# A change to a kernel

A Trainium2 kernel in raw Bass. Each change is traced through the code before it is run; then its result is given, and at the end why.

## The inputs

From the reference program:

~~~python
D_MODEL = 1024
BATCH = 1
SEQ = 256
DEPTH = 1
DEC_BATCH = 1
DEC_SEQ = 1024
PAST_LEN = 128
N_META = 16
RWKV_HEADS = 8
RWKV_HEAD_DIM = 64
RWKV_WIDTH = RWKV_HEADS * RWKV_HEAD_DIM
DIFF_HEADS = 4
DIFF_QK_DIM = 64
DIFF_V_DIM = 2 * DIFF_QK_DIM
DIFF_WIDTH = DIFF_HEADS * DIFF_V_DIM
MIX_WIDTH = RWKV_WIDTH + DIFF_WIDTH
DIFF_QK_WIDTH = DIFF_HEADS * 2 * DIFF_QK_DIM
IN_WIDTH = 3 * RWKV_WIDTH + 2 * DIFF_QK_WIDTH + DIFF_WIDTH
DECAY_LORA = 64
AAA_LORA = 64
GATE_LORA = 160
CONV_WIDTH = 3
ROPE_THETA = 500000.0
ROPE_DIMS = DIFF_QK_DIM // 4
D_FF = -(-8 * D_MODEL // (3 * 256)) * 256
Q_BLOCK = 128
NORM_EPS = 1e-6
GN_EPS = 64e-5
DECAY_SCALE = math.exp(-0.5)
kernel_name = "hymba_rwkv7_diffattn_encoder"
~~~

The reference program's inputs, by name, type and shape:

~~~text
x_prompt: float32 [1, 256, 1024]
x_sample: float32 [1, 1024, 1024]
meta_tokens: float32 [16, 1024]
ln1_g: float32 [1, 1024]
w_in: float32 [1, 1024, 3072]
conv_rkv: float32 [1, 3, 1536]
mix_w: float32 [1, 2, 1024]
mix_a: float32 [1, 2, 1024]
mix_g: float32 [1, 1024]
decay_w0: float32 [1, 2, 512]
decay_w1: float32 [1, 2, 1024, 64]
decay_w2: float32 [1, 2, 64, 512]
aaa_a0: float32 [1, 2, 512]
aaa_a1: float32 [1, 2, 1024, 64]
aaa_a2: float32 [1, 2, 64, 512]
gate_g1: float32 [1, 1024, 160]
gate_g2: float32 [1, 160, 512]
k_k: float32 [1, 512]
k_a: float32 [1, 512]
r_k: float32 [1, 8, 64]
lnx_g: float32 [1, 512]
lnx_b: float32 [1, 512]
q_norm_g: float32 [1, 64]
k_norm_g: float32 [1, 64]
diff_lambdas: float32 [1, 4, 64]
subln_g: float32 [1, 128]
w_out: float32 [1, 1024, 1024]
ln2_g: float32 [1, 1024]
w_gate: float32 [1, 1024, 2816]
w_up: float32 [1, 1024, 2816]
w_down: float32 [1, 2816, 1024]
~~~

## The kernel

This version passes the check below. Parts that the changes do not touch are left out, as marked.

~~~python
import math
from contextlib import ExitStack
import numpy as np
import concourse.bass as bass
from concourse import mybir
from concourse.alu_op_type import AluOpType as ALU
F32 = mybir.dt.float32
F32R = mybir.dt.float32r
ACT = mybir.ActivationFunctionType
AX_X = mybir.AxisListType.X
ds = bass.ds
P = 128
D = 1024
META = 16
LEN_A, LEN_B = META + 256, META + 1024
TOK = LEN_A + LEN_B
KT = D // P
CUTS = (0, 512, 1024, TOK)
TN = len(CUTS) - 1
OUT_TILES = 10
SPLIT = 5
HALF = SPLIT * P
CH = 64
CH_A, CH_B = -(-LEN_A // CH), -(-LEN_B // CH)
CHUNKS = CH_A + CH_B
PAD_B = CH_A * CH
PTOK = CHUNKS * CH
TT = -(-TOK // P)
RW = 512
FT = RW // P
HEADS = 4
HD = 64
FF = 2816
FFT = FF // P
# ... lines 35 to 37 left out
BLK = 32
GS = 4
NG = -(-CHUNKS // GS)
UNITS = GS * 2 * FT
EACH = 2 * FT
# ... lines 43 to 57 left out
    row = np.arange(P)
# ... lines 59 to 76 left out
        before = s[:, None] < t[None, :] if d == 0 else s[:, None] > t[None, :]
# ... lines 78 to 98 left out
    keep = np.ones((P, 2, CHUNKS), np.float32)
# ... lines 100 to 111 left out
PRIMED = 2
class Ctx(ExitStack):
    def __init__(self, nc, stage):
        super().__init__()
        self.nc, self.stage, self.sems = nc, stage, []
    def sb(self, name, shape, dtype=F32):
        return self.enter_context(self.nc.sbuf_tensor(f"{self.stage}_{name}", list(shape), dtype))
    def ps(self, name, shape=(P, 512)):
        return self.enter_context(self.nc.psum_tensor(f"{self.stage}_{name}", list(shape), F32))
    def far(self, name, shape, dtype=F32):
        return self.enter_context(self.nc.sbuf_tensor(f"{self.stage}_{name}", list(shape), dtype, side="right"))
    def sem(self, name):
        self.sems.append(self.nc.alloc_semaphore(name=f"{self.stage}_{name}"))
        return self.sems[-1]
    def lend(self, sems):
        self.sems = [own for own in self.sems if all(own is not sem for sem in sems)]
# ... lines 128 to 131 left out
        self.sems = []
    def prime(self, eng, done=()):
        done = dict(done)
        for i, sem in enumerate(self.sems):
# ... lines 136 to 138 left out
class Chain:
    def __init__(self, eng, sem, base=0):
        self.eng, self.sem, self.base, self.n = eng, sem, base, 0
    def __call__(self, ins):
        self.n += 1
        ins.then_inc(self.sem, 1)
        self.eng.wait_ge(self.sem, PRIMED + self.base + self.n)
def wide(ap, axis, shape):
    return ap.unsqueeze(axis).to_broadcast(list(shape))
def cut(t, lo, n):
    return t[:, lo:lo + n]
def token_sums(nc, out, squares, head):
    for w in range(TT):
        last = nc.tensor.matmul(out[:, w * head.shape[1]:(w + 1) * head.shape[1]], squares[:, w * P:(w + 1) * P], head,
                                start=True, stop=True)
# ... lines 154 to 157 left out
        last = nc.tensor.matmul(out[:, w * P:w * P + tn], values[:, w * P:(w + 1) * P], ident[:, 0:tn],
                                start=True, stop=True)
# ... lines 160 to 162 left out
def three_pass(nc, out, lhsT, rhs, start, stop, onto_kept=False):
    (lh, ll), (rh, rl) = lhsT, rhs
    nc.tensor.matmul(out, ll, rh, start=start, stop=False, skip_group_check=onto_kept)
    nc.tensor.matmul(out, lh, rl, start=False, stop=False, skip_group_check=onto_kept)
    return nc.tensor.matmul(out, lh, rh, start=False, stop=stop, skip_group_check=onto_kept)
RANGES = ((0, CH_A, 0, LEN_A), (17, CHUNKS, LEN_A + 12 * CH, LEN_B - 12 * CH), (CH_A, 11, LEN_A, 6 * CH), (11, 17, LEN_A + 6 * CH, 6 * CH))
def norm_project_prep(nc, g):
    MT = 3072 // P
# ... lines 171 to 175 left out
    BANKS, LATER_BANKS, CHANGE = 4, 3, PIECES // 2
# ... lines 177 to 184 left out
    finished = {last_piece(p): p for p in range(MT)}
# ... lines 186 to 189 left out
    NU = len(UNITS_OF)
# ... lines 191 to 202 left out
        w = [[c.sb(f"w{s}{part}", (P, KT, P), F32R) for part in ("high", "rest")] for s in range(2)]
        raw = [c.sb(f"raw{s}", (P, TOK)) for s in range(2)]
# ... lines 205 to 222 left out
        tot, st = late.sb("tot", (P, 2, 512 // CH)), late.sb("st", (P, 2, 2 * 512 // P))
        sx = [late.sb(f"sx{d}", (P, 512 // CH, 4, CH)) for d in range(2)]
        with Ctx(nc, "parts") as parts:
            g.nh, g.nl = (parts.sb(n, (P, KT, TT * P), F32R) for n in ("nh", "nl"))
# ... lines 227 to 229 left out
        acc = [c.ps(f"acc{s}") for s in range(BANKS)]
        gate_ps, quarter_ps = c.ps("gate"), c.ps("quarter")
        pair_ps = [c.ps(f"pair{d}") for d in range(2)]
        tp = [gate_ps, quarter_ps]
        psw, psa, pss, psb, psq = acc[3], gate_ps, quarter_ps, pair_ps[0], pair_ps[1]
        ident, heads, head_sum, keep = g.ident, g.heads, g.head_sum, g.keep_sb
        w_in, stored = ([c.sem(f"{n}{s}") for s in range(2)] for n in ("w_in", "stored"))
        done, copied, conved, chain, cut_high, cut_rest = (c.sem(n) for n in ("done", "copied", "conved", "chain", "cut_high", "cut_rest"))
        squared, averaged, rooted, inverted = (c.sem(n) for n in ("squared", "averaged", "rooted", "inverted"))
        scaled, turned, taken, high, rest = (c.sem(n) for n in ("scaled", "turned", "taken", "high", "rest"))
# ... lines 240 to 242 left out
        whole, neared, weighted, mixed_s, used = (c.sem(n) for n in ("whole", "neared", "weighted", "mixed_s", "used"))
# ... lines 244 to 247 left out
        k_squared, sums, floored, k_rooted, k_inverted, in_rows, spreads, normed = (
            c.sem(n) for n in ("k_squared", "sums", "floored", "k_rooted", "k_inverted", "in_rows", "spreads", "normed"))
# ... lines 250 to 290 left out
                def store(p):
                    if p < CONV:
                        sp.wait_ge(conved, p + 1)
                    else:
                        sp.wait_ge(copied, last_piece(p) + 1)
                    sp.dma_start(g.proj[ORDER[p] * P:(ORDER[p] + 1) * P, :], (mixed if p < CONV else raw)[p % 2][:, :]
                                 ).then_inc(stored[p % 2], 16)
# ... lines 298 to 412 left out
                def turn(t):
                    pe.wait_ge(scaled, t + 1)
                    for b in range(2):
                        if t:
                            pe.wait_ge(taken, 2 * t + b - 1)
                        for kt in range(KT // 2):
                            at = (b * KT // 2 + kt) * P
                            last = nc.tensor.transpose(tp[b][:, kt * P:(kt + 1) * P], x[t][:, at:at + P], ident[:, :])
                        last.then_inc(turned, 1)
# ... lines 422 to 530 left out
                def root(t):
                    act.wait_ge(averaged, t + 1)
                    nc.scalar.activation(rms[:, t:t + 1], mean[:, t:t + 1], ACT.Sqrt).then_inc(rooted, 1)
                def scale(t):
                    act.wait_ge(inverted, t + 1)
                    nc.scalar.activation(x[t], x[t], ACT.Copy, scale=rstd[:, t:t + 1]).then_inc(scaled, 1)
# ... lines 537 to 901 left out
    chained = Chain(pool, chain)
# ... lines 903 to 916 left out
def chunks_and_mix(nc, g):
    LAST, FIRSTS = CHUNKS - 1, CHUNKS // 2
    TILES, PAIRS = FIRSTS, EACH // 2
# ... lines 920 to 929 left out
    PIECES, PU = EACH // 2, 2
    BONUS_AT = (5, 6, 9, 10, 13, 14, 15, 16)
    with Ctx(nc, "ch") as c:
        masks, same, decay, ident = g.masks, g.same, g.decay, g.turner
# ... lines 934 to 938 left out
        kept = c.sb("kept", (P, EACH, CH))
# ... lines 940 to 953 left out
        st, scale = c.sb("st", (P, 2, TILES, EACH)), c.sb("scale", (P, TILES, EACH))
        gated = ops_all[:, 1:3, :, :, :].rearrange("p s u x t -> p (s u x t)")[:, 0:PAIRS * PTOK].rearrange("p (k c t) -> p k c t", k=PAIRS, t=CH)
        z = g.y_first[:, :, :, :].rearrange("p m e t -> p (m e t)").rearrange("p (k c t) -> p k c t", k=PAIRS, t=CH)
        gate = [inner[i // 2][:, i % 2, :] for i in range(4)]
        tp = [*from_state, *to_state]
        floored, rooted, inverted, done_late = (c.sem(n) for n in ("floored", "rooted", "inverted", "done_late"))
        gates, gate_kept, shifted = c.sem("gates"), c.sem("gate_kept"), c.sem("shifted")
        scaled, turned, gated_y, done = c.sem("scaled"), c.sem("turned"), c.sem("gated_y"), c.sem("done")
# ... lines 962 to 968 left out
        CHAN, TOKS = HALVES, HALVES[::-1]
# ... lines 970 to 1119 left out
                def turn(m):
                    pe.wait_ge(scaled, m + 1)
                    if m >= 4:
                        pe.wait_ge(gated_y, m - 3)
                    for k in range(PAIRS):
                        last = nc.tensor.transpose(tp[m % 4][:, k * P:(k + 1) * P], flat(g.y_last[:, m, 2 * k:2 * k + 2, :]), ident[:, :])
                    last.then_inc(turned, 1)
# ... lines 1127 to 1240 left out
                def root(b):
                    lo, hi = BATCHES[b]
                    act.wait_ge(floored, b + 1)
                    nc.scalar.activation(st[:, 1, lo:hi, :], st[:, 0, lo:hi, :], ACT.Sqrt).then_inc(rooted, 1)
# ... lines 1245 to 1368 left out
def solve_and_attention_in(nc, g):
    TILES, BANKS, SLOTS = 2 * HEADS, 3, 3
# ... lines 1371 to 1373 left out
        raw, sq0 = [g.raw_first, c.sb("raw1", (P, TOK))], c.sb("sq0", (P, TOK))
        heads = c.sb("heads", (P, 2 * len(QUADS) * P))
        mean, ident, swap, centre = (g.ahead_small[n] for n in ("part_mean", "ident", "swap", "centre"))
        swapped = c.sb("swapped", (P, 2))
        st = [c.sb(f"st{s}", (P, PTOK8)) for s in range(2)]
# ... lines 1379 to 1390 left out
        psn, banks = c.ps("psn", (P, 3 * 512)), c.ps("banks", (P, BANKS * 512))
        psq, psg = c.ps("psq"), c.ps("psg")
        squared, sums, meaned, rooted, inverted, spreads, roped = (
            c.sem(n) for n in ("squared", "sums", "meaned", "rooted", "inverted", "spreads", "roped"))
        small_in, blanked, swap_made, swap_kept = (
            c.sem(n) for n in ("small_in", "blanked", "swap_made", "swap_kept"))
        sined, cosed, added = (c.sem(n) for n in ("sined", "cosed", "added"))
        heads_turned, heads_copied, v_turned, v_copied = (c.sem(n) for n in ("heads_turned", "heads_copied", "v_turned", "v_copied"))
        loaded, swp_in, v_in, below_stored, v_stored = (
            [c.sem(f"{n}{s}") for s in range(2)] for n in ("loaded", "swp_in", "v_in", "below_stored", "v_stored"))
# ... lines 1401 to 1403 left out
        products, kept, turned = (c.sem(n) for n in ("products", "kept", "turned"))
# ... lines 1405 to 1592 left out
                def root(t):
                    act.wait_ge(inverted, t + 1)
                    if t >= 2:
                        act.wait_ge(spreads, t - 1)
                    nc.scalar.activation(rows[t % 2][:, :], st[t % 2][:, :], ACT.Sqrt).then_inc(rooted, 1)
                def keep(n):
                    grp = n // GS
                    act.wait_ge(products, n + 1)
                    if n % GS == 0 and grp >= 2:
                        act.wait_ge(turned, grp - 1)
                        act.wait_ge(below_stored[grp % 2], 32 * (grp // 2))
                    got = banks[:, n % BANKS * 512:(n % BANKS + 1) * 512].rearrange("p (u t) -> p u t", t=CH)
                    to = slice(n % GS * 2 * FT, (n % GS + 1) * 2 * FT)
                    for q, quad in enumerate(QUADS):
                        lo = q % 2 * BLK
                        nc.scalar.copy(diag[grp % 2][quad, to, :], got[quad, :, lo:lo + BLK])
                    for q in (1, 3):
                        last = nc.scalar.copy(below[grp % 2][QUADS[q], to, :], got[QUADS[q], :, 0:BLK])
                    last.then_inc(kept, 1)
# ... lines 1612 to 1684 left out
def attention(nc, g):
# ... lines 1686 to 1691 left out
    NU = len(units)
# ... lines 1693 to 1696 left out
        ident = c.sb("ident", (P, P))
        pr = [[c.sb(f"pr{s}{x}", (P, LEN_B)) for x in range(2)] for s in range(2)]
        amT = [c.sb(f"amT{s}", (P, 9, P)) for s in range(2)]
        st = [c.sb(f"st{s}", (P, 2, 4)) for s in range(2)]
# ... lines 1701 to 1706 left out
        ident_in, lam_in, chain, lamb = c.sem("ident_in"), c.sem("lam_in"), c.sem("chain"), c.sem("lamb")
# ... lines 1708 to 1710 left out
        turned, act_copied, tail_copied = c.sem("turned"), c.sem("act_copied"), c.sem("tail_copied")
# ... lines 1712 to 1760 left out
                def turn(k, b):
                    ln = units[k][3]
                    if b == 0:
                        pe.wait_ge(diffed, PRIMED + k + 1)
                    if b == 1 and k + 1 < ALL:
                        pe.wait_ge(exped[0], PRIMED + k + 2)
                    for w in tiles_of[k][b]:
                        kn = min(P, ln - w * P)
                        last = nc.tensor.transpose(turned_tile(b, w)[0:kn, :], pr[k % 2][0][:, w * P:w * P + kn], ident[:, :])
                    last.then_inc(turned, 1)
# ... lines 1771 to 1887 left out
def attention_out_and_solve_out(nc, g):
    NU = OUT_TILES
    with Ctx(nc, "as") as c:
# ... lines 1891 to 1895 left out
        PU = UNITS // 2
        PIECES = len(range(0, CHUNKS, GS // 2))
        half = [c.sb(f"half{s}", (P, PU, BLK)) for s in range(2)]
        half_ps, whole_ps = ([c.ps(f"{n}{s}") for s in range(2)] for n in ("half_ps", "whole_ps"))
        turn_ps = c.ps("turn_ps", (P, 3 * 512))
        st = c.sb("st", (P, 3, HEADS, NU))
        ident, sg = c.sb("ident", (P, P)), c.sb("sg", (P, 1))
# ... lines 1903 to 1910 left out
        stored = [c.sem(f"stored{s}") for s in range(2)]
        squared, summed, floored, inverted, rooted, scaled, turned, kept = (
            c.sem(n) for n in ("squared", "summed", "floored", "inverted", "rooted", "scaled", "turned", "kept"))
# ... lines 1914 to 1918 left out
        with nc.Block() as block:
# ... lines 1920 to 1977 left out
                def scale(h):
                    dve.wait_ge(rooted, 1)
                    nc.vector.tensor_tensor(g.o_rows[:, h], g.o_rows[:, h], wide(st[:, 2, h, :], 2, (P, NU, P)), ALU.mult
                                            ).then_inc(scaled, 1)
# ... lines 1982 to 2041 left out
            def _(act):
                def square(h):
                    nc.scalar.activation(sq[h], g.o_rows[:, h], ACT.Square).then_inc(squared, 1)
                def root():
                    act.wait_ge(inverted, 1)
                    nc.scalar.activation(st[:, 2, :, :], st[:, 1, :, :], ACT.Sqrt).then_inc(rooted, 1)
# ... lines 2048 to 2065 left out
                for p in range(HEADS - 1, PIECES):
                    keep_half(p)
                    if p % 2 and 3 <= p < 3 + 2 * HEADS:
# ... lines 2069 to 2086 stand in the diff
        m0_loaded, m0_cut, m0_rest = c.sem("m0_loaded"), c.sem("m0_cut"), c.sem("m0_rest")
        c.sems.append(g.z_stored)
        HK = KT // 2
        FROM_ATTENTION, FROM_Z = slice(HK, KT), slice(0, HK)
# ... lines 2091 to 2095 left out
        m_cut, m_rest = c.sem("m_cut"), c.sem("m_rest")
        loaded = [c.sem(f"loaded{s}") for s in range(2)]
        products = [c.sem(f"products{s}") for s in range(2)]
        added, squared, rooted, scaled = c.sem("added"), c.sem("squared"), c.sem("rooted"), c.sem("scaled")
        chain = [c.sem(f"chain{s}") for s in range(2)]
        turned, taken = c.sem("turned"), c.sem("taken")
        n_high, n_rest = c.sem("n_high"), c.sem("n_rest")
        summed, t3_cut = c.sem("summed"), c.sem("t3_cut")
        t4 = g.spread_h[:, :, :]
        new_first, new_second = (xn[:, n * 512:(n + 1) * 512].rearrange("p (k t) -> p k t", t=P) for n in range(2))
# ... lines 2106 to 2111 stand in the diff
            def _(sp):
# ... lines 2113 to 2123 left out
                sp.dma_start(ident[:, :], g.small_of("ident")).then_inc(weights, 16)
                def load_m(s, t):
                    sp.wait_ge(m_rest, PRIMED + t - 1)
                    sp.dma_start(m[s][:, :, :], g.mix[:, ds(t * P, P)].rearrange("(k p) t -> p k t", p=P)
                                 ).then_inc(m_loaded[s], 16)
                def load_x(s, t, skipped, stores=None):
# ... lines 2130 to 2139 stand in the diff
                load_m0(FROM_Z, m_loaded[0])
# ... lines 2141 to 2145 left out
                with sp.Fori(0, PAIRS - 1) as i:
                    for s in range(2):
                        t = 2 * i + s
# ... lines 2149 to 2160 stand in the diff
            @block.tensor
            def _(pe):
# ... lines 2163 to 2175 left out
                def product(i, s, t):
                    pe.wait_ge(m_rest, PRIMED + t + 1)
                    pe.wait_ge(chain[s], PRIMED + 2 * i)
                    for b in range(2):
                        cols = slice(b * 512, (b + 1) * 512)
# ... lines 2181 to 2184 left out
                def turn(t):
                    pe.wait_ge(scaled, PRIMED + t + 1)
                    pe.wait_ge(taken, PRIMED + t)
                    for k in range(KT):
                        last = nc.tensor.transpose(tp[:, k // 4, (k % 4) * P:(k % 4 + 1) * P],
                                                   xn[:, k * P:(k + 1) * P], ident[:, :])
                    last.then_inc(turned, 1)
                first_product()
                with pe.Fori(0, PAIRS - 1) as i:
                    product(i, 1, 2 * i + 1)
                    turn(2 * i)
                    product(i + 1, 0, 2 * i + 2)
# ... lines 2197 to 2203 stand in the diff
                    act.wait_ge(w_loaded[w], PRIMED + 16)
                    nc.scalar.copy(w_high[weight_at(w)], piece(w)).then_inc(w_cut, 1)
                def cut_m0(ks, loaded_sem, sem):
                    act.wait_ge(loaded_sem, PRIMED + 16)
                    nc.scalar.copy(m_high[0][:, ks, :], m[0][:, ks, :]).then_inc(sem, 1)
# ... lines 2209 to 2212 left out
                def high(t):
                    act.wait_ge(taken, PRIMED + t + 1)
                    nc.scalar.copy(g.nh[:, :, ds(t * P, P)], n2[:, :, ds(t * P, P)]).then_inc(n_high, 1)
                def cut_t3(t):
                    act.wait_ge(summed, PRIMED + SUMS * (t - SPLIT) + 3)
                    at = (t - SPLIT) * P
                    nc.scalar.copy(g.t3[0][:, :, at:at + P], new_first).then_inc(t3_cut, 1)
# ... lines 2220 to 2226 stand in the diff
                for w in range(4):
# ... lines 2228 to 2233 left out
                with act.Fori(0, SPLIT // 2) as i:
# ... lines 2235 to 2239 left out
                    high(2 * i + 1)
# ... lines 2241 to 2251 stand in the diff
                    dve.wait_ge(w_cut, PRIMED + w + 1)
                    nc.vector.tensor_tensor(w_low[weight_at(w)], piece(w), w_high[weight_at(w)].bitcast(F32), ALU.subtract
                                            ).then_inc(w_rest, 1)
                def rest_m0(ks, cut_sem, sem):
# ... lines 2256 to 2258 left out
                def rest_m(s, t):
                    dve.wait_ge(m_cut, PRIMED + t + 1)
                    nc.vector.tensor_tensor(m_low[s][:, :, :], m[s][:, :, :], m_high[s][:, :, :].bitcast(F32), ALU.subtract
                                            ).then_inc(m_rest, 1)
                def rest(t):
                    dve.wait_ge(n_high, PRIMED + t + 1)
# ... lines 2265 to 2292 stand in the diff
                        rest(t)
                def token_sums_of(t):
                    u = t - SPLIT
# ... lines 2296 to 2298 left out
                    dve.wait_ge(taken, PRIMED + t + 1)
                    dve.wait_ge(n_rest, PRIMED + SPLIT)
                    nc.vector.tensor_tensor(first, new_first, first, ALU.subtract).then_inc(summed, 1)
# ... lines 2302 to 2307 stand in the diff
                    dve.wait_ge(t3_cut, PRIMED + u + 1)
                    nc.vector.tensor_tensor(g.t3[1][:, :, at], new_first, g.t3[0][:, :, at].bitcast(F32), ALU.subtract).then_inc(summed, 1)
# ... lines 2310 to 2316 left out
                with dve.Fori(0, SPLIT // 2) as i:
                    tile(i, 0, 2 * i, 0)
                    tile(i, 1, 2 * i + 1, 0)
# ... lines 2320 to 2325 stand in the diff
    P1, P2, P7, P5, P6, P4, P3 = range(7)
# ... lines 2327 to 2333 stand in the diff
    D1, D2, D6, D7, D4, D5, D3 = range(7)
    DOWN = [(p, k) for p in range(7) for k in range(HF)]
    DOWNS = len(DOWN)
# ... lines 2337 to 2339 left out
    KEPT = {(0, P1): 1, (1, P1): 2, (0, P7): 3, (0, P5): 4, (1, P7): 5, (1, P5): 6}
# ... lines 2341 to 2359 stand in the diff
        left_high, left_low = [nh[:, s, :] for s in range(RING)], [nl[:, s, :] for s in range(RING)]
        right_high = [nl[:, 3 + s, 0:512] for s in range(RING)]
        right_low = [nh[:, 6, 0:512], nh[:, 7, 0:512], nl[:, 6, 0:512]]
        tiles_in = lambda flat: [flat[:, t * 512:(t + 1) * 512] for t in range(SPLIT)]
        flat_n2 = n2[:, :, :].rearrange("p k t -> p (k t)")
        rows = [tiles_in(flat_n2[:, s * 2560:(s + 1) * 2560]) for s in range(2)]
# ... lines 2366 to 2376 stand in the diff
        X_CUTS = (0, 4, 8, HF)
# ... lines 2378 to 2384 left out
        raw_in = g.raw_in
# ... lines 2386 to 2403 left out
        QUARTERS = ((0, 0), (1, 0), (1, 1), (0, 1))
        def x_loaded(eng, i, k):
            eng.wait_ge(x_in[i][k // 4], 16)
        with nc.Block() as block:
            @block.sync
            def _(sp):
# ... lines 2410 to 2424 left out
                def load_x(i, n):
                    half, b = i % 2, i // 2
# ... lines 2427 to 2429 left out
                def load_rows(turn):
                    half, b = QUARTERS[turn]
# ... lines 2432 to 2437 left out
                    for t in range(SPLIT):
                        row = (half * SPLIT + t) * P
# ... lines 2440 to 2492 left out
            def _(pe):
# ... lines 2494 to 2510 left out
                def up(q):
# ... lines 2512 to 2521 left out
                    for n in range(2):
                        cols = slice(n * CW, (n + 1) * CW)
                        for k in range(HK):
                            ks = slice(k * P, (k + 1) * P)
# ... lines 2526 to 2555 left out
                def down(i):
# ... lines 2557 to 2561 left out
                    for t in range(SPLIT):
# ... lines 2563 to 2565 left out
                        last = three_pass(nc, bank(p, t), (left_high[s][:, tok], left_low[s][:, tok]), (right_high[s], right_low[s]), begins, ends,
                                          p in (D2, D4, D3))
                        if ends:
# ... lines 2569 to 2575 stand in the diff
            @block.scalar
            def _(act):
                def cut_left(q):
                    j, y, p = UP[q]
                    m = 2 * j + y
                    if p in (P1, P2, P4):
                        act.wait_ge(raw_in[y], PRIMED + 32 * (j + 1))
                    else:
                        act.wait_ge(added, 4 * m + {P7: 1, P6: 2, P5: 3, P3: 4}[p])
                    left_free(act, q)
                    nc.scalar.copy(lefts[:, q % LEFTS, 0, :], raw[:, y, QUARTER[p], :]).then_inc(high, 1)
                def cut_right(to, whole_t):
                    nc.scalar.copy(to[0][:, :, :], whole_t).then_inc(t_high, 1)
# ... lines 2589 to 2600 stand in the diff
                        to = p7_kept
                    else:
                        if y:
                            act.wait_ge(silued, 4 * j + 2)
# ... lines 2605 to 2608 left out
                        to = p5_kept
                    nc.scalar.copy(in_two(to), got(y, p)).then_inc(kept, 1)
                def silu(j, name):
                    if name == "11":
                        product_done(act, j, 0, P2)
# ... lines 2614 to 2619 stand in the diff
                        if j:
                            act.wait_ge(combined, 4 * j)
                            if name != "12":
                                act.wait_ge(h_stored[{"22": 4, "21": 1}[name]], 16 * j)
                        of = {"22": in_two(p5_kept), "21": got(0, P4), "12": got(0, P3)}[name]
                        nc.scalar.activation(in_two(gate[name]), of, ACT.Silu).then_inc(silued, 1)
# ... lines 2626 to 2642 left out
                def keep_down(p):
                    if p == D1:
                        for slot in s_of:
                            act.wait_ge(h_stored[slot], 16 * HF)
                    to = {D1: d1_kept, D7: d7_kept, D5: d5_kept}[p]
# ... lines 2648 to 2657 stand in the diff
                    if q > UPS and DOWN[q - UPS - 1][1] == LAST and DOWN[q - UPS - 1][0] in (D1, D7, D5):
                        keep_down(DOWN[q - UPS - 1][0])
                    if q + AHEAD < UPS:
                        cut_left(q + AHEAD)
                    else:
# ... lines 2663 to 2674 stand in the diff
                tt = nc.vector.tensor_tensor
                def add_left(q):
                    j, y, p = UP[q]
                    part = lambda n: raw[:, y, n, :]
                    m = 2 * j + y
                    if p == P7:
                        dve.wait_ge(raw_in[y], PRIMED + 32 * (j + 1))
                        tt(part(2), part(0), part(2), ALU.subtract).then_inc(added, 1)
                    if p == P5:
                        dve.wait_ge(low, pos[j, y, P7] + 1)
                        tt(part(2), part(3), part(2), ALU.subtract).then_inc(added, 1)
                        dve.wait_ge(added, 4 * m + 2)
                        tt(part(0), part(0), part(2), ALU.add).then_inc(added, 1)
                    if p == P3:
                        dve.wait_ge(added, 4 * m + 3)
                        tt(part(1), part(1), part(2), ALU.subtract).then_inc(added, 1)
                def rest_left(q):
                    j, y, p = UP[q]
                    dve.wait_ge(high, q + 1)
                    tt(lefts[:, q % LEFTS, 1, :], raw[:, y, QUARTER[p], :], lefts[:, q % LEFTS, 0, :].bitcast(F32), ALU.subtract).then_inc(low, 1)
                def rest_right(to, whole_t, turn):
                    dve.wait_ge(t_high, turn)
                    tt(to[1][:, :, :], whole_t, to[0][:, :, :].bitcast(F32), ALU.subtract).then_inc(t_low, 1)
                def onto(j, y, p, name):
                    n = {"22": 1, "21": 2, "12": 3}[name]
                    to = in_two(p5_kept) if name == "22" else got(y, p)
                    if name == "22":
                        dve.wait_ge(kept_sum, 2 * j + y + 1)
# ... lines 2703 to 2709 stand in the diff
                        tt(in_two(gate[name]), to, in_two(gate[name]), ALU.mult).then_inc(multiplied, 1)
                def finished(j, y, p):
                    if p == P2 and y == 1:
                        product_done(dve, j, y, p)
                        dve.wait_ge(silued, 4 * j + 1)
                        tt(in_two(gate["11"]), got(1, P2), in_two(gate["11"]), ALU.mult).then_inc(multiplied, 1)
                    if p == P5:
                        dve.wait_ge(kept, 6 * j + KEPT[y, P5])
                        tt(p5_kept, p7_kept, p5_kept, ALU.add).then_inc(kept_sum, 1)
# ... lines 2719 to 2725 stand in the diff
                    if p == P3:
# ... lines 2727 to 2738 left out
                def add_right(i):
                    p, k = DOWN[i]
                    row = lambda n: x[n][:, k, :]
# ... lines 2742 to 2784 left out
                def last_quarters(part, t):
# ... lines 2786 to 2792 left out
                        tt(rows[0][t], rows[0][t], d7_kept[t], ALU.add).then_inc(out_made, 1)
# ... lines 2794 to 2803 stand in the diff
                    elif i < DOWNS:
                        add_right(i)
                    if 0 < q <= UPS:
# ... lines 2807 to 2813 left out
                    if 0 < q <= UPS and UP[q - 1][1:] == (1, P3):
                        combine(UP[q - 1][0])
# ... lines 2816 to 2823 stand in the diff
        self.x = dram["x"]
# ... lines 2825 to 2838 left out
        self.keep = dram["keep"]
    def lend_ahead(self, nc):
        self.ahead = Ctx(nc, "ahead")
# ... lines 2842 to 2853 left out
def encoder(nc, g):
# ... lines 2855 to 2863 left out
    g.x1 = scratch("x1", (OUT_TILES * P, D))
    g.h = scratch("h", (FFT // 2, P, 7, HALF))
    with Ctx(nc, "all") as whole:
        g.par_sb = whole.sb("par", (P, NPAR))
        with Ctx(nc, "mixer") as mixer:
# ... lines 2869 to 2875 left out
            with Ctx(nc, "first") as first:
# ... lines 2877 to 2881 left out
                    g.at = solve.sb("at", (P, NG, BLK, BLK))
# ... lines 2883 to 2889 left out
                with Ctx(nc, "rows") as rows:
# ... lines 2891 to 2901 left out
# ... lines 2902 to 2913 stand in the diff
# ... lines 2914 to 2957 left out
~~~

## The check

Each version is built for the chip and then run in the instruction-level simulator with its race detector on. The run must end, and the outputs must be finite and agree with the reference within bounds. A version can fail by a data race, a semaphore race, a deadlock, NaN or inf, wrong values, a read of memory that it has not written, or a refusal by the build. The simulator fills memory that was never written with NaN and refuses most reads of bytes that still belong to an earlier tile.

## Change 1, to the kernel above

~~~diff
--- before.py
+++ after.py
@@ -2069,18 +2069,20 @@
                         keep_head(p // 2 - 1)
 def out_project(nc, g):
     with Ctx(nc, "op") as c:
+        lefts = g.lefts
+        by_tile = lambda slot: lefts[:, slot, :, :].rearrange("p h (k t) -> p (h k) t", t=P)
+        m = [by_tile(2 + s).bitcast(F32) for s in range(2)]
         w_high, w_low = (c.sb(n, (P, KT, D), F32R) for n in ("w_high", "w_low"))
-        m_high, m_low = ([c.sb(f"{n}{s}", (P, KT, P), F32R) for s in range(2)] for n in ("m_high", "m_low"))
-        ident = c.sb("ident", (P, P))
-        m = [c.sb(f"m{s}", (P, KT, P)) for s in range(2)]
-        x = [c.sb(f"x{s}", (P, D)) for s in range(2)]
+        m_high, m_low = ([by_tile(at), c.sb(f"{n}1", (P, KT, P), F32R)] for at, n in enumerate(("m_high", "m_low")))
+        x = [c.sb("x0", (P, D))[:, :], cut(g.early, 0, D)]
+        ident = cut(g.early, D, P)
+        early_sum = g.early[:, :].rearrange("p (y t) -> p y t", y=2)
         xn = c.sb("xn", (P, D))
         st = c.sb("st", (P, 4))
         n2 = g.n2
         last_w = n2[:, :, :].rearrange("p k t -> p (k t)")[:, 0:KT * 512].rearrange("p (s k n) -> p s k n", s=2, n=512)
         raw_w = [g.raw[:, 0], g.raw[:, 1], last_w[:, 0], last_w[:, 1]]
-        acc = [c.ps(f"acc{s}", (P, 2, 512)) for s in range(2)]
-        tp = c.ps("tp", (P, 2, 512))
+        acc, tp = g.banks[0:2], g.banks[2]
         raw_in = [c.sem(f"raw_in{y}") for y in range(2)]
         weights, stored = c.sem("weights"), c.sem("stored")
         w_loaded = [c.sem(f"w_loaded{w}") for w in range(8)]
@@ -2106,6 +2108,11 @@
         SUMS = 6
         gain = cut(g.par_sb, PCOLS["ln2_g"], KT)
         PAIRS = OUT_TILES // 2
+        HF = FFT // 2
+        CW = HALF // 2
+        up_done, left_high, left_low, left_added, kept = (nc.alloc_semaphore(name=f"ahead_{n}") for n in ("done", "high", "low", "added", "kept"))
+        g.begun = {"done": up_done, "high": left_high, "low": left_low, "added": left_added, "kept": kept}
+        quarter_of = lambda q: (q % 2, (0, 0, 1, 1, 2)[q])
         c.callback(c.reset)
         with nc.Block() as block:
             @block.sync
@@ -2130,10 +2137,10 @@
                     if stores is not None:
                         sp.wait_ge(scaled, PRIMED + stores)
                         sp.wait_ge(stored, PRIMED + 16 * stores)
-                    sp.dma_start(x[s][:, :], g.x[ds(t * P + skipped, P), :]).then_inc(loaded[s], 16)
+                    sp.dma_start(x[s], g.x[ds(t * P + skipped, P), :]).then_inc(loaded[s], 16)
                 def store(s, t):
                     sp.wait_ge(added, PRIMED + t + 1)
-                    sp.dma_start(g.x1[ds(t * P, P), :], x[s][:, :]).then_inc(stored, 16)
+                    sp.dma_start(g.x1[ds(t * P, P), :], x[s]).then_inc(stored, 16)
                 for w in range(2, 5):
                     weights_part(w)
                 sp.wait_ge(g.z_stored, PRIMED + g.z_stores)
@@ -2149,12 +2156,12 @@
                         load_m(s, t + 2)
                         store(s, t)
                         load_x(s, t + 2, 2 * META, stores=t + 1)
-                store(0, OUT_TILES - 2)
                 for y, src in enumerate((g.w_gate, g.w_up)):
                     sp.wait_ge(w_rest, PRIMED + 2 * (y + 1))
                     for tile in range(2):
-                        sp.dma_start(g.raw[:, y, 2 * tile:2 * tile + 2, :], src[tile * (FFT // 2)].rearrange("p (q k) n -> p q (k n)", q=2)
+                        sp.dma_start(g.raw[:, y, 2 * tile:2 * tile + 2, :], src[tile * HF].rearrange("p (q k) n -> p q (k n)", q=2)
                                      ).then_inc(raw_in[y], 16)
+                store(0, OUT_TILES - 2)
                 store(1, OUT_TILES - 1)
                 g.raw_in = c.lend(raw_in)
                 sp.wait_ge(stored, PRIMED + 16 * OUT_TILES)
@@ -2197,7 +2204,27 @@
                     turn(2 * i + 1)
                 product(PAIRS - 1, 1, OUT_TILES - 1)
                 turn(OUT_TILES - 2)
-                turn(OUT_TILES - 1)
+                def up_half(q, n):
+                    y, part = quarter_of(q)
+                    cols = slice(n * CW, (n + 1) * CW)
+                    if n == 0:
+                        pe.wait_ge(left_low, q + 1)
+                        pe.wait_ge(n_rest, PRIMED + SPLIT)
+                        if part:
+                            pe.wait_ge(kept, y + 1)
+                        else:
+                            pe.wait_ge(added, PRIMED + OUT_TILES - 1 + y)
+                    for k in range(HK):
+                        ks, row = slice(k * P, (k + 1) * P), part * HK + k
+                        last = three_pass(nc, acc[y][:, n, 0:CW], (lefts[:, q, 0, ks], lefts[:, q, 1, ks]),
+                                          (g.nh[:, row, cols], g.nl[:, row, cols]), part == 0 and k == 0, k == HK - 1, part == 1)
+                    if n:
+                        last.then_inc(up_done, 1)
+                for q in range(4):
+                    if q == 2:
+                        turn(OUT_TILES - 1)
+                    up_half(q, 0)
+                    up_half(q, 1)
             @block.scalar
             def _(act):
                 def cut_w(w):
@@ -2220,7 +2247,9 @@
                 def tile(i, s, t):
                     act.wait_ge(added, PRIMED + t + 1)
                     act.wait_ge(turned, PRIMED + t)
-                    nc.scalar.activation(xn[:, :], x[s][:, :], ACT.Square, accum_out=st[:, 0:1]).then_inc(squared, 1)
+                    nc.scalar.activation(xn[:, :], x[s], ACT.Square, accum_out=st[:, 0:1]).then_inc(squared, 1)
+                    root(i, s)
+                def root(i, s):
                     act.wait_ge(chain[s], PRIMED + 2 * i + 1)
                     nc.scalar.activation(st[:, 2:3], st[:, 1:2], ACT.Sqrt).then_inc(rooted, 1)
                 cut_m0(FROM_ATTENTION, m0_loaded, m0_cut)
@@ -2241,11 +2270,49 @@
                 tile(SPLIT // 2, 0, SPLIT - 1)
                 cut_m(SPLIT // 2 + 1, 0, SPLIT + 1)
                 high(SPLIT - 1)
+                def cut_left(q):
+                    y, part = quarter_of(q)
+                    act.wait_ge(raw_in[y], PRIMED + 32)
+                    if q < 2:
+                        act.wait_ge(products[0], PRIMED + PAIRS)
+                    elif q < 4:
+                        act.wait_ge(m_rest, PRIMED + OUT_TILES - 3 + q)
+                    else:
+                        act.wait_ge(left_added, 1)
+                        act.wait_ge(up_done, 1)
+                    nc.scalar.copy(lefts[:, q % 4, 0, :], g.raw[:, y, part, :]).then_inc(left_high, 1)
+                def keep(y):
+                    act.wait_ge(up_done, y + 1)
+                    act.wait_ge(stored, PRIMED + 16 * OUT_TILES)
+                    if y:
+                        act.wait_ge(turned, PRIMED + OUT_TILES)
+                    else:
+                        act.wait_ge(scaled, PRIMED + OUT_TILES)
+                    nc.scalar.copy(early_sum[:, y, :].rearrange("p (n t) -> p n t", n=2), acc[y][:, :, 0:CW]).then_inc(kept, 1)
+                def square_last():
+                    act.wait_ge(added, PRIMED + OUT_TILES)
+                    act.wait_ge(taken, PRIMED + OUT_TILES - 1)
+                    nc.scalar.activation(tp[:, :, :].rearrange("p b n -> p (b n)"), x[1], ACT.Square, accum_out=st[:, 0:1]).then_inc(squared, 1)
                 for t in range(SPLIT, OUT_TILES):
-                    tile(t // 2, t % 2, t)
+                    if t == OUT_TILES - 2:
+                        cut_left(0)
+                        cut_left(1)
+                    if t == OUT_TILES - 1:
+                        cut_left(2)
+                        cut_left(3)
+                        square_last()
+                        cut_t3(t - 1)
+                        root(t // 2, t % 2)
+                    else:
+                        tile(t // 2, t % 2, t)
                     if t + 2 < OUT_TILES:
                         cut_m(t // 2 + 1, t % 2, t + 2)
-                    cut_t3(t)
+                    if t < OUT_TILES - 2:
+                        cut_t3(t)
+                keep(0)
+                keep(1)
+                cut_left(4)
+                cut_t3(OUT_TILES - 1)
             @block.vector
             def _(dve):
                 def rest_w(w):
@@ -2265,28 +2332,48 @@
                     at = ds(t * P, P)
                     nc.vector.tensor_tensor(g.nl[:, :, at], n2[:, :, at], g.nh[:, :, at].bitcast(F32), ALU.subtract
                                             ).then_inc(n_rest, 1)
-                def tile(i, s, t, half, ahead=True):
-                    chained = Chain(dve, chain[s], 2 * i)
+                def rest_left(q):
+                    y, part = quarter_of(q)
+                    dve.wait_ge(left_high, q + 1)
+                    nc.vector.tensor_tensor(lefts[:, q % 4, 1, :], g.raw[:, y, part, :], lefts[:, q % 4, 0, :].bitcast(F32), ALU.subtract
+                                            ).then_inc(left_low, 1)
+                def add_x(i, s):
                     dve.wait_ge(products[s], PRIMED + i + 1)
                     dve.wait_ge(loaded[s], PRIMED + 16 * i + 16)
-                    nc.vector.tensor_tensor(x[s][:, :].rearrange("p (b n) -> p b n", b=2), acc[s][:, :, :],
-                                            x[s][:, :].rearrange("p (b n) -> p b n", b=2), ALU.add
+                    nc.vector.tensor_tensor(x[s].rearrange("p (b n) -> p b n", b=2), acc[s][:, :, :],
+                                            x[s].rearrange("p (b n) -> p b n", b=2), ALU.add
                                             ).then_inc(added, 1)
+                def mean(s, t):
                     dve.wait_ge(squared, PRIMED + t + 1)
                     nc.vector.tensor_scalar(st[:, 1:2], st[:, 0:1], 1.0 / D, 1e-6, ALU.mult, ALU.add
                                             ).then_inc(chain[s], 1)
-                    chained.n += 1
+                def scale(i, s, t):
+                    chained = Chain(dve, chain[s], 2 * i)
+                    chained.n = 1
                     dve.wait_ge(rooted, PRIMED + t + 1)
                     chained(nc.vector.reciprocal(st[:, 3:4], st[:, 2:3]))
-                    nc.vector.tensor_scalar(xn[:, :], x[s][:, :], st[:, 3:4], None, ALU.mult).then_inc(scaled, 1)
+                    nc.vector.tensor_scalar(xn[:, :], x[s], st[:, 3:4], None, ALU.mult).then_inc(scaled, 1)
+                def tile(i, s, t, half, ahead=True):
+                    if t is not OUT_TILES - 1:
+                        add_x(i, s)
+                        mean(s, t)
+                    scale(i, s, t)
                     if ahead:
                         rest_m(s, t + 2)
+                    if t is OUT_TILES - 2:
+                        for q in range(4):
+                            rest_left(q)
+                    if t is OUT_TILES - 1:
+                        dve.wait_ge(raw_in[0], PRIMED + 32)
+                        nc.vector.tensor_tensor(g.raw[:, 0, 2, :], g.raw[:, 0, 0, :], g.raw[:, 0, 2, :], ALU.subtract).then_inc(left_added, 1)
                     dve.wait_ge(turned, PRIMED + t + 1)
                     by_gain = lambda to: nc.vector.tensor_tensor(
                         to, tp[:, :, :].rearrange("p b (k t) -> p b k t", k=4),
                         gain.rearrange("p (b k) -> p b k", b=2).unsqueeze(3).to_broadcast([P, 2, 4, P]), ALU.mult).then_inc(taken, 1)
                     if half:
                         by_gain(xn[:, :].rearrange("p (b k t) -> p b k t", b=2, k=4))
+                        if t == OUT_TILES - 2:
+                            add_x(i, 1)
                         token_sums_of(t)
                     else:
                         by_gain(n2[:, :, ds(t * P, P)].rearrange("p (b k) t -> p b k t", b=2))
@@ -2302,6 +2389,8 @@
                     nc.vector.tensor_tensor(t4[:, :, at], second, new_second, ALU.subtract).then_inc(summed, 1)
                     ready(1)
                     nc.vector.tensor_tensor(new_first, new_second, new_first, ALU.subtract).then_inc(summed, 1)
+                    if t == OUT_TILES - 2:
+                        mean(1, OUT_TILES - 1)
                     ready(2)
                     nc.vector.tensor_tensor(t4[:, :, at], t4[:, :, at], first, ALU.add).then_inc(summed, 1)
                     nc.vector.tensor_copy(second, new_second).then_inc(summed, 1)
@@ -2320,6 +2409,7 @@
                 tile(SPLIT // 2, 0, SPLIT - 1, 0)
                 for t in range(SPLIT, OUT_TILES):
                     tile(t // 2, t % 2, t, 1, ahead=t + 2 < OUT_TILES)
+                rest_left(4)
 def ffn(nc, g):
     HK, HF, CW = KT // 2, FFT // 2, HALF // 2
     LEFTS, RING, AHEAD = 4, 3, 2
@@ -2327,7 +2417,7 @@
     QUARTER = (0, 1, 2, 0, 2, 3, 1)
     UP = [(j, y, p) for j in range(HF)
           for y, p in ((0, P1), (1, P1), (0, P2), (1, P2), *((y, p) for y in range(2) for p in (P7, P5, P6, P4, P3)))]
-    UPS, LAST = len(UP), HF - 1
+    UPS, LAST, BEGUN = len(UP), HF - 1, 4
     pos = {step: q for q, step in enumerate(UP)}
     PAIR = {(0, P1): 0, (0, P2): 0, (1, P1): 1, (1, P2): 1, (0, P7): 2, (0, P4): 2, (0, P5): 3, (0, P3): 3, (0, P6): 0,
             (1, P7): 1, (1, P4): 1, (1, P5): 2, (1, P3): 2, (1, P6): 3}
@@ -2341,19 +2431,22 @@
     S2, S3, S1, S4 = 2, 3, 5, 6
     with Ctx(nc, "ff") as c:
         nh, nl, n2, raw = g.nh, g.nl, g.n2, g.raw
-        lefts = c.sb("lefts", (P, LEFTS, 2, 512), F32R)
+        lefts = g.lefts
+        early_sum = g.early[:, :].rearrange("p (y t) -> p y t", y=2)
         spread_h = g.spread_h
         with Ctx(nc, "sums") as sums:
             t2_whole = sums.sb("t2", (P, 4, HK, HALF))[:, 3, :, :]
         with Ctx(nc, "right") as right:
             t1, t2, t4, b22 = ([right.sb(f"{name}_{part}", (P, HK, HALF), F32R) for part in ("high", "low")] for name in ("t1", "t2", "t4", "b22"))
+        g.early_room.close()
         g.third.close()
         x = [c.sb(f"x{i}", (P, HF, 512)) for i in range(4)]
         d5_room, d7_room = c.sb("d5_room", (P, SPLIT * 512)), c.sb("d7_room", (P, 512))
         pair_of = lambda t: (t[0][:, :, :], t[1][:, :, :])
         rights = [(nh[:, 0:HK, :], nl[:, 0:HK, :]), (nh[:, HK:KT, :], nl[:, HK:KT, :]), *(pair_of(t) for t in (g.t3, t1, t2, t4, b22))]
         t1_whole, b22_whole, t4_whole = n2[:, 0:HK, :], n2[:, HK:KT, :], spread_h[:, :, :]
-        first_sum, gate = [n2[:, y, :] for y in range(2)], {name: n2[:, at, :] for name, at in (("11", 2), ("21", 5), ("12", 6), ("22", 7))}
+        first_sum = lambda j, y: n2[:, y, :] if j else early_sum[:, y, :]
+        gate = {name: n2[:, at, :] for name, at in (("11", 2), ("21", 5), ("12", 6), ("22", 7))}
         p7_kept, p5_kept = n2[:, 3, :], n2[:, 4, :]
         s_of = {S2: spread_h[:, 0, :], S3: spread_h[:, 1, :], S1: spread_h[:, 2, :], S4: spread_h[:, 3, :]}
         left_raw = [raw[:, 0, :, :].rearrange("p q n -> p (q n)")[:, s * HALF:(s + 1) * HALF] for s in range(RING)]
@@ -2366,11 +2459,13 @@
         d1_kept = tiles_in(spread_h[:, :, :].rearrange("p s t -> p (s t)"))
         d7_kept = [*(raw[:, 1, q, :] for q in range(4)), d7_room[:, :]]
         d5_kept = tiles_in(d5_room[:, :])
-        acc = [c.ps(f"acc{b}", (P, 2, 512)) for b in range(4)]
+        acc = g.banks
         in_two = lambda t: t.rearrange("p (n t) -> p n t", n=2)
         got = lambda y, p: acc[PAIR[y, p]][:, :, 0:CW]
         bank = lambda p, t: (lambda b: acc[b // 2][:, b % 2, :])(BANK_RING[(SPLIT * ADD_GROUP[p] + t) % 8])
-        done, high, low, added, kept, silued = (c.sem(n) for n in ("done", "high", "low", "added", "kept", "silued"))
+        done, high, low, added, kept = (g.begun[n] for n in ("done", "high", "low", "added", "kept"))
+        c.sems += g.begun.values()
+        silued = c.sem("silued")
         whole, u2, kept_sum, multiplied, combined = (c.sem(n) for n in ("whole", "u2", "kept_sum", "multiplied", "combined"))
         h_stored = [c.sem(f"h_stored{n}") for n in range(7)]
         t2_made, t_high, t_low = (c.sem(n) for n in ("t2_made", "t_high", "t_low"))
@@ -2569,7 +2664,7 @@
                             last.then_inc(downed, 1)
                     if not ends:
                         last.then_inc(done, 1)
-                for q in range(UPS):
+                for q in range(BEGUN, UPS):
                     up(q)
                 for i in range(DOWNS):
                     down(i)
@@ -2589,12 +2684,8 @@
                 def keep(j, y, p):
                     product_done(act, j, y, p)
                     if p == P1:
-                        if j:
-                            act.wait_ge(whole, 6 * (j - 1) + 3 * y + 3)
-                        elif y == 0:
-                            act.wait_ge(t2_made, 1)
-                            act.wait_ge(t_low, 1)
-                        to = first_sum[y]
+                        act.wait_ge(whole, 6 * (j - 1) + 3 * y + 3)
+                        to = first_sum(j, y)
                     elif p == P7:
                         if j or y:
                             act.wait_ge(kept_sum, 2 * j + y)
@@ -2614,6 +2705,9 @@
                         if j:
                             act.wait_ge(combined, 4 * j)
                             act.wait_ge(h_stored[0], 16 * j)
+                        else:
+                            act.wait_ge(t2_made, 1)
+                            act.wait_ge(t_low, 1)
                         nc.scalar.activation(in_two(gate["11"]), got(0, P2), ACT.Silu).then_inc(silued, 1)
                     else:
                         act.wait_ge(whole, 6 * j + {"22": 1, "21": 2, "12": 3}[name])
@@ -2648,10 +2742,12 @@
                     for t in range(SPLIT):
                         act.wait_ge(downed, SPLIT * p + t + 1)
                         nc.scalar.copy(to[t], bank(p, t)).then_inc(down_kept, 1)
-                cut_left(0)
-                cut_left(1)
                 cut_right(t1, t1_whole)
-                for q in range(UPS + DOWNS - AHEAD):
+                cut_left(5)
+                act.wait_ge(t2_made, 1)
+                cut_right(t2, t2_whole)
+                silu(0, "11")
+                for q in range(BEGUN, UPS + DOWNS - AHEAD):
                     before = UP[q - 1] if 0 < q <= UPS else None
                     if before and before[2] in (P1, P7, P5):
                         keep(*before)
@@ -2663,12 +2759,9 @@
                         cut_down(q + AHEAD - UPS)
                     if before and before[1] == 0 and before[2] in (P2, P6, P4, P3):
                         silu(before[0], {P2: "11", P6: "22", P4: "21", P3: "12"}[before[2]])
-                    if q == 0:
-                        act.wait_ge(t2_made, 1)
-                        cut_right(t2, t2_whole)
-                    if q == 1:
+                    if q == BEGUN:
                         cut_right(t4, t4_whole)
-                    if q == 2:
+                    if q == BEGUN + 1:
                         cut_right(b22, b22_whole)
             @block.vector
             def _(dve):
@@ -2703,7 +2796,7 @@
                     else:
                         product_done(dve, j, y, p)
                     dve.wait_ge(u2, 2 * j + y + 1)
-                    tt(to, to, in_two(first_sum[y]), ALU.add).then_inc(whole, 1)
+                    tt(to, to, in_two(first_sum(j, y)), ALU.add).then_inc(whole, 1)
                     if y:
                         dve.wait_ge(whole, 6 * j + 3 + n)
                         dve.wait_ge(silued, 4 * j + n + 1)
@@ -2719,7 +2812,7 @@
                     if p == P6:
                         product_done(dve, j, y, p)
                         dve.wait_ge(kept, 6 * j + KEPT[y, P1])
-                        tt(in_two(first_sum[y]), got(y, p), in_two(first_sum[y]), ALU.add).then_inc(u2, 1)
+                        tt(in_two(first_sum(j, y)), got(y, p), in_two(first_sum(j, y)), ALU.add).then_inc(u2, 1)
                         onto(j, y, p, "22")
                     if p == P4:
                         onto(j, y, p, "21")
@@ -2794,10 +2887,14 @@
                     else:
                         rows_loaded(3)
                         tt(rows[1][t], d1_kept[t], rows[1][t], ALU.add).then_inc(u2_added, 1)
-                rest_left(0)
-                rest_left(1)
                 tt(t2_whole, b22_whole, t1_whole, ALU.subtract).then_inc(t2_made, 1)
-                for q in range(UPS + DOWNS + 1):
+                add_left(BEGUN + 1)
+                rest_right(t1, t1_whole, 1)
+                rest_left(BEGUN + 1)
+                dve.wait_ge(t2_made, 1)
+                rest_right(t2, t2_whole, 2)
+                finished(0, 1, P2)
+                for q in range(BEGUN, UPS + DOWNS + 1):
                     i = q + AHEAD - UPS
                     if q + AHEAD < UPS:
                         add_left(q + AHEAD)
@@ -2816,8 +2913,8 @@
                     if UPS <= q < UPS + DOWNS and DOWN[q - UPS][0] == D3 and 1 <= DOWN[q - UPS][1] <= 2 * SPLIT:
                         n = DOWN[q - UPS][1] - 1
                         last_quarters(n // SPLIT, n % SPLIT)
-                    if q < 4:
-                        rest_right(*((t1, t1_whole), (t2, t2_whole), (t4, t4_whole), (b22, b22_whole))[q], q + 1)
+                    if q < BEGUN + 2:
+                        rest_right(*((t4, t4_whole), (b22, b22_whole))[q - BEGUN], q - BEGUN + 3)
 class Tensors:
     def __init__(self, dram, out):
         self.out = out
@@ -2902,12 +2999,16 @@
                     g.solved.close()
                     chunks_and_mix(nc, g)
         with Ctx(nc, "normed") as normed:
+            g.banks = [normed.ps(f"acc{b}", (P, 2, 512)) for b in range(4)]
             g.nh, g.nl = (normed.sb(n, (P, KT, HALF), F32R) for n in ("nh", "nl"))
             g.n2 = normed.sb("n2", (P, KT, HALF))
             g.raw = normed.sb("raw", (P, 2, 4, 512))
             g.spread_h = normed.sb("spread_h", (P, 4, HALF))
             g.third = Ctx(nc, "third")
             g.t3 = [g.third.far(part, (P, KT // 2, HALF), F32R) for part in ("high", "low")]
+            g.early_room = Ctx(nc, "early")
+            g.early = g.early_room.far("early", (P, 2 * HALF))
+            g.lefts = normed.sb("lefts", (P, 4, 2, 512), F32R)
             out_project(nc, g)
             ffn(nc, g)
 def laid_out(inputs):
~~~

### Trace

1. The hunks in order.
 - `out_project` buffers: `m`, `m_high[0]` and `m_low[0]` move into `g.lefts`; `x[1]` and `ident` move into `g.early`; `acc, tp` become `g.banks[0:2]` and `g.banks[2]`.
 - Five unprimed semaphores are made as `g.begun`.
 - SP: the `g.raw` loads move ahead of `store(0, 8)`.
 - PE: `up_half` for q=0..3 surrounds `turn(9)`.
 - ACT: `root` is split out; `cut_left`, `keep` and `square_last` are added.
 - DVE: `tile` is split into `add_x`, `mean` and `scale`; `rest_left` and `left_added` are added.
 - `ffn`: `BEGUN = 4`, `early_sum`, `first_sum(j, y)`, shared banks, new prologues, loops starting at 4.
 - `encoder`: `g.banks`, `g.early` and `g.lefts` are allocated.

2. Space, in bytes per partition. Normed: nh and nl 40960, n2 20480, raw 16384, spread_h 10240, t3 20480, early 5120, lefts 16384, together 130048. Op: w_high and w_low 65536, m_high1 and m_low1 8192, x0 4096, xn 4096, st 16, together 81936. The total is 211984, against 211472 before. The Trainium skill's SBUF page leaves about 208 KiB, or 212992. That leaves somewhat under 1,000 for `par`, whose `NPAR` is left out. In `ffn`, 130048 plus the `right` tensors' 81920 is 211968, no worse. PSUM: four tiles of two banks fill exactly eight.

3. Does `lefts` hold live data when it is cut? `by_tile` merges (2, 4) steps of 512 and 128 into 8 steps of 128, matching KT. Slots 0 and 1 are m_high[0] and m_low[0], last read by product(4,0,8). `cut_left(0)` waits `products[0], PRIMED + PAIRS`, the fifth product. Slots 2 and 3 are m[0] and m[1]; `PRIMED + OUT_TILES - 3 + q` gives 9 for q=2 and 10 for q=3, namely rest_m of tiles 8 and 9. Both fit.

4. Raw loads. SP has passed `load_x(1, 9, stores=8)`, so DVE has scaled tile 7 and all weight pieces were consumed before the first product was done. Each y gets two DMAs of 16, so `PRIMED + 32` is the full count.

5. Tile 8. DVE runs add_x(4,0), mean, scale, then rest_left(0..3), which needs left_high 4. ACT runs cut_left(0), cut_left(1), tile(8), then cut_left(2) and cut_left(3), none of which needs anything later from DVE. DVE proceeds to turned 9, by_gain and `add_x(i, 1)`, which raises added to 10.
 `square_last` needs added 10 and taken 9; both have been issued by then. `mean(1, 9)` comes after the third summed operation and waits squared 10, which ACT supplies before `cut_t3(8)`. `cut_t3(8)` needs summed 18+3, already incremented. root(9) needs chain[1] PRIMED+9: four pairs plus this mean. No cycle appears.

6. Does `square_last` collide in `tp`? by_gain(8) has read it (taken 9). turn(9) waits scaled 10, which follows squared 10 through mean, root and scale. Its 1024 fp32 outputs cover banks 4 and 5, and ScalarE may write PSUM in a 4-byte dtype. `st[:, 0:1]` was read by mean(8), and ACT's root(8) had waited on that mean. The order is complete.

7. xn at tile 9: cut_t3(8) reads new_first, and DVE waits t3_cut before its last sum; scale(9) follows with rooted and a chained reciprocal. `t is OUT_TILES - 1` compares cached small integers, and in the Fori `t` is an expression, so it takes the ordinary branch.

8. PE quarters. q=0 waits left_low 1, n_rest and added 9; q=1 waits added 10. Thus banks 0/1 and 2/3 have been read by add_x. Part 0 starts at k=0 in each bank, with 320 columns. turn(9) precedes q=2, which waits kept 1; q=3 waits kept 2. The PSUM page says that a matmul without first_mm adds where the bits are set, so part 1 adds onto part 0, as P2 onto P1 requires. Only transposes in other banks come between.

9. `keep(0)` overwrites early columns 0:640, inside x[1]. It waits stored for all ten tiles and scaled 10, covering the DMA and the DVE read. `keep(1)` writes 640:1280, including ident at 1024:1152, and waits turned 10. turn(9) does not depend on kept, so nothing cycles. `cut_left(4)` needs left_added 1, which DVE issues before its turned 10 wait; the closing `cut_t3(9)` feeds DVE's last sums.

10. Carried counts: done 4, high 5, low 5, added 1, kept 2. UP[4] is (0,0,P7) and UP[5] is (0,0,P5). add_left(5) waits low 5, adds one, waits added 2 and adds another, reaching the 3 that `cut_left(5)` wants. KEPT for P1 is 1 and 2, matching the two copies. `c.sems += g.begun.values()` hands the five to ffn's clear.

11. Prologue of ffn: silu "11" writes n2[:, 2], part of t1_whole. It waits t2_made and t_low 1, so both DVE readers are done.

12. Early bytes in ffn: x[3] spans about 172032 to 194560 before par's offset and crosses early at about 187392, from row 7 upwards. The load of a row comes long after early_sum's last use at j=0. For j at least 1, `first_sum` is n2.

13. Does `finished(0, 1, P2)` run twice? The DVE loop starts at q=4, whose UP[3] is (0,1,P2), and `if 0 < q <= UPS:` opens a body that is left out. A `finished(*UP[q - 1])` there would multiply gate "11" again, in place and with no wait between, and raise multiplied once too often. The ACT loop has no such overlap, since its silu belonged to q=3. The printed lines do not show the body, so this remains an open doubt rather than a finding.

14. Every printed ordering closes. The riskiest new access is `keep` writing over x[1] and ident, closed by `act.wait_ge(stored, PRIMED + 16 * OUT_TILES)` with the scaled and turned waits. The remaining risks are the unseen body of step 13, which would most likely show as a race on gate "11", and the thin space margin. The forecast is a pass, with reserve.

Verdict before the run: it passes the check (chance of passing: 62 in 100).

### Result

The version failed with a data race.

~~~text
RaceCondition: Single-core race (core 0)
READ(normed_n2) without proper synchronization with prior op WRITE(normed_n2) which is DVE instruction #1654, but this READ is only synchronized with DVE instructions through #1651.
Prior Instruction I-24138 : DVE TensorTensor wait:S[ff_silued]>=1 out=[dt.float32@normed_n2_set+1280:[[5120, 128], [1, 640]]] in=[dt.float32@normed_acc1_set:[[1024, 128], [512, 2], [1, 320]], dt.float32@normed_n2_set+1280:[[5120, 128], [1, 640]]] op=AluOpType.mult  update:S[ff_multiplied]++1
Current Instruction I-24141 : DVE TensorTensor wait:S[ff_silued]>=1 out=[dt.float32@normed_n2_set+1280:[[5120, 128], [1, 640]]] in=[dt.float32@normed_acc1_set:[[1024, 128], [512, 2], [1, 320]], dt.float32@normed_n2_set+1280:[[5120, 128], [1, 640]]] op=AluOpType.mult  update:S[ff_multiplied]++1
~~~

## Trying a fix

Step 13 found it. I-24138 is the prologue's `finished(0, 1, P2)`; I-24141 repeats it from the loop at q=4, in place on gate "11" (offset 1280), synchronized only through #1651, not #1654. One call must go; the prologue's is the added one.

~~~diff
--- before.py
+++ after.py
@@ -2894,5 +2894,4 @@
                 dve.wait_ge(t2_made, 1)
                 rest_right(t2, t2_whole, 2)
-                finished(0, 1, P2)
                 for q in range(BEGUN, UPS + DOWNS + 1):
                     i = q + AHEAD - UPS
~~~

The multiply then runs once, at q=4, and `multiplied` regains its count. After it DVE likely runs `rest_left(6)`, which wants high 7; ACT supplies that with `cut_left(6)` without needing the multiply, so no cycle appears. PE can reach steps 4 to 6 without acc[1]. No space or other count moves. The remaining risk is a second fault in left-out waits of ffn, hidden because the run stopped here. Chance of passing: 87 in 100.

The patched version passed the check.

The run confirms that the second issue was the whole reported fault and that no other fault hid behind it in the simulator; the patched version was not run on a chip. The patch cures: `gate["11"]` is multiplied once and no wait is added. It gives up only the hand-written multiply in the prologue. That the loop's body calls `finished` was read from the message, since those lines are left out. No second place needs mending.

## Why change 1 failed

The Trainium skill's VectorE page says that the DRAIN does not make a same-engine read-after-write safe. Before the change the loop alone multiplied this gate, once for each `j`, so there was no second multiply of the same `j` to order. A wait between them would quiet only the race report: the gate would hold the silu times the product squared. A chip would be harmed by the code's own arithmetic, even with the pair ordered (not run).

The trace in hindsight. Step 13 found the place and the mechanism, then set it aside as "an open doubt rather than a finding", and step 14 forecast a pass. The printed lines carried it further. The guard `if 0 < q <= UPS:` excludes q = 0 and admits q = UPS, which suits work on `UP[q - 1]`, and the neighbouring `combine(UP[q - 1][0])` uses that index. Before the change, no prologue line of the printed DVE code called `finished`, so the loop was the likely place of the multiply for (0, 1, P2). The loop's new start, 4, minus 1 names that same step.

Step 13 also had the useful contrast: ACT's `silu(0, "11")` belongs to `UP[2]`, the loop's old q = 3, and so is rightly moved out. The DVE counterpart belongs to q = 4 and stays in the patched version's loop. Its phrase "with no wait between" needs narrowing: the second call does wait, but on nothing the first multiply increments. Step 8's "Only transposes in other banks come between" is too narrow: the quarter matmuls of the other `y` come between as well, but they are in other banks too, so its conclusion stands.

To carry over. When a software-pipelined loop is made to start later and its skipped trips are written out by hand, list for each engine which steps the first remaining trip handles, its lags and leads included, and check that the hand-written part neither repeats nor omits it.
